# A change to a kernel

A Trainium2 kernel in raw Bass. Each change is traced through the code before it is run; then its result is given, and at the end why.

## The inputs

From the reference program:

~~~python
D_MODEL = 1024
BATCH = 1
SEQ = 256
DEPTH = 2
SSM_GROUP = 16
SSM_GROUPS = 32
SSM_WIDTH = SSM_GROUP * SSM_GROUPS
SSM_STATE = 64
N_HEADS = 8
HEAD_DIM = 64
V_DIM = 2 * HEAD_DIM
QK_WIDTH = N_HEADS * 2 * HEAD_DIM
ATTN_WIDTH = N_HEADS * V_DIM
Q_BLOCK = 128
ROPE_THETA = 10000.0
IN_COLS = SSM_WIDTH + 2 * QK_WIDTH + ATTN_WIDTH + 2 * D_MODEL
SPLITS = [SSM_WIDTH,
          SSM_WIDTH + QK_WIDTH,
          SSM_WIDTH + 2 * QK_WIDTH,
          SSM_WIDTH + 2 * QK_WIDTH + ATTN_WIDTH,
          SSM_WIDTH + 2 * QK_WIDTH + ATTN_WIDTH + D_MODEL]
D_FF = 2816
N_EXPERTS = 8
TOP_K = 2
N_DENSE = (DEPTH + 1) // 2
N_MOE = DEPTH // 2
EPS = 1e-6
SUBLN_EPS = 1e-5
kernel_name = 'hybrid_s5_diffattn_moe_trunk'
~~~

The reference program's inputs, by name, type and shape:

~~~text
x: float32 [1, 256, 1024]
positions: int32 [1, 256]
mix_norm: float32 [2, 1024]
w_in: float32 [2, 1024, 5632]
ssm_lambda_re: float32 [2, 32, 64]
ssm_lambda_im: float32 [2, 32, 64]
ssm_log_dt: float32 [2, 32]
ssm_b_re: float32 [2, 32, 64, 16]
ssm_b_im: float32 [2, 32, 64, 16]
ssm_c_re: float32 [2, 32, 16, 64]
ssm_c_im: float32 [2, 32, 16, 64]
ssm_d: float32 [2, 32, 16]
w_glu: float32 [2, 512, 512]
b_glu: float32 [2, 512]
lambda_q1: float32 [2, 64]
lambda_k1: float32 [2, 64]
lambda_q2: float32 [2, 64]
lambda_k2: float32 [2, 64]
subln: float32 [2, 128]
w_proj_ssm: float32 [2, 512, 1024]
w_proj_attn: float32 [2, 1024, 1024]
w_out: float32 [2, 1024, 1024]
ffn_norm: float32 [2, 1024]
dense_w_gate: float32 [1, 1024, 2816]
dense_w_up: float32 [1, 1024, 2816]
dense_w_down: float32 [1, 2816, 1024]
router_w: float32 [1, 1024, 8]
moe_w_gate: float32 [1, 8, 1024, 2816]
moe_w_up: float32 [1, 8, 1024, 2816]
moe_w_down: float32 [1, 8, 2816, 1024]
final_norm: float32 [1024]
~~~

## The kernel

This version passes the check below. Parts that the changes do not touch are left out, as marked.

~~~python
import math
from contextlib import ExitStack
import numpy as np
import concourse.bass as bass
from concourse import mybir
F32 = mybir.dt.float32
F32R = mybir.dt.float32r
BF16 = mybir.dt.bfloat16
I32 = mybir.dt.int32
U32 = mybir.dt.uint32
ALU = mybir.AluOpType
ACT = mybir.ActivationFunctionType
AX_X = mybir.AxisListType.X
P = 128
SEQ, D, DEPTH = 256, 1024, 2
NT = SEQ // P
# ... lines 17 to 26 left out
FF, EXPERTS = 2816, 8
FB = 256
NJ = FF // FB
# ... lines 30 to 33 left out
MAX_ROUNDS = EXPERTS + 3
# ... lines 35 to 39 left out
SEG = 33
# ... lines 41 to 69 left out
FFN_SLOTS = [("g", 0), ("u", 0)]
# ... lines 71 to 74 left out
NB = 6
ROUND_SLOTS = [(w, 0, h) for w in "gu" for h in range(2)]
# ... lines 77 to 81 left out
LAST_UP = [ROUND_AT["u" if j < NB - 1 else "gu", j, 1] for j in range(NB)]
# ... lines 83 to 128 left out
TR = []
for _l in range(DEPTH):
# ... lines 131 to 136 left out
                TR += [(_l, _w, 2 * _h), (_l, _w, 2 * _h + 1)]
    TR += [(_l, "h2", g) for g in range(4)]
    if _l == 0:
# ... lines 140 to 146 stand in the diff
    ctx = ExitStack()
    with ctx:
        here = [(nc.sbuf_base + 63) // 64 * 64]
        def at(name, shape, dt, addr):
            return nc.alloc_sbuf_tensor_at(name, list(shape), dt, offset=addr)
# ... lines 152 to 164 left out
        def sem(name):
            return ctx.enter_context(nc.semaphore(name))
# ... lines 167 to 219 left out
        a_u, a_yh, a_yl = room(4096), room(4096), room(4096)
# ... lines 221 to 229 left out
        xn = at("x_normed", [P, NT, D], F32, a_v)
# ... lines 231 to 267 left out
        aTl = at("actT_lo", [P, 2, 2, SEQ], F32R, a_yh)
# ... lines 269 to 273 left out
        bTl = at("eactT_lo", [P, 2, 4, P], F32R, a_hT + 4096)
        rawx = at("w_raw_more", [P, 1, SLOT], F32, a_tab + 8192)
        whx = [at("w_hi_more0", [P, 1, SLOT], F32R, a_rr), at("w_hi_more1", [P, 1, SLOT], F32R, a_tab + 16384)]
# ... lines 277 to 282 stand in the diff
        xnm = at("x_normed_mid", [P, NT, D], BF16, a_att + 2048)
        xnl = at("x_normed_lo", [P, NT, D], BF16, a_hT + 8192)
        ST = at("selectT", [P, SEQ], F32R, a_att + 1024)
        gfin = at("final_gain", [P, D], F32, a_u)
        outt = at("out_tok", [P, NT, D], F32, a_k)
        mp = [a_tab]
        def rt(name, shape, dt=F32):
            a = mp[0]
            mp[0] += size(shape, dt)
            return at(name, shape, dt, a)
        rw = rt("router_w", [P, KD, EXPERTS])
        rwh = rt("router_w_hi", [P, KD, EXPERTS], F32R)
        rwl = rt("router_w_lo", [P, KD, EXPERTS], F32R)
        lgT = rt("logits_by_expert", [P, SEQ])
        lg = rt("logits", [P, NT, 8])
        top = rt("top8", [P, NT, 8])
        topi = rt("top8_at", [P, NT, 8], U32)
        topf = rt("top_at_f", [P, NT, 8])
        five = rt("per_expert", [P, 1 + 2 * NT, 8])
        iota8, placed, G = five[:, 0], five[:, 1:1 + NT], five[:, 1 + NT:]
# ... lines 303 to 306 left out
        g1 = rt("gate_first", [P, NT])
        g2 = rt("gate_second", [P, NT])
        M = rt("chosen", [P, NT, 8])
        below = rt("below", [P, P], BF16)
        onesb = rt("ones_bf16", [P, P], BF16)
        Mb = rt("chosen_bf16", [P, NT, 8], BF16)
        belowf = rt("below_f", [P, P])
        ones = rt("ones", [P, P])
        cnt = rt("expert_counts", [P, 8])
        over = rt("over", [P, 8])
        overc = rt("over_cum", [P, 8])
        ohr = rt("over_round", [P, 3, 8])
        prod = rt("over_prod", [P, 3, 1 + 2 * NT, 8])
        picked = rt("over_picked", [P, 3, 1 + 2 * NT])
        placeR = rt("round_place", [P, NT, 12])
        gateR = rt("round_gate", [P, NT, 12])
        eF = rt("round_expert_f", [P, 12])
        eI = rt("round_expert", [P, 12], I32)
        rF = rt("rounds_f", [P, 2])
# ... lines 326 to 331 stand in the diff
        def su(name, shape, dt=F32):
            a = sp_[0]
# ... lines 334 to 355 left out
        def bank(b):
            return PS[:, b, :]
        s_raw = [sem(f"raw_landed{p}") for p in range(NR)]
        s_hi, s_lo, s_used = sem("w_hi_ready"), sem("w_lo_ready"), sem("w_used")
        s_x0, s_cols, s_c, s_b = sem("x_landed"), sem("columns_landed"), sem("c_landed"), sem("b_landed")
        s_lam = sem("lambda_rows_landed")
        s_gf, s_rw, s_out = sem("final_gain_landed"), sem("router_landed"), sem("out_stored")
        s_pool, s_dve, s_actc = sem("pool_step"), sem("dve_step"), sem("act_step")
        s_const = sem("constants_ready")
        s_q1, s_lams, s_lame = sem("decay_angle_ready"), sem("lambda_sums_ready"), sem("lambda_exp_ready")
        s_ang, s_trig, s_dt = sem("angles_ready"), sem("trig_ready"), sem("dt_ready")
        s_bl, s_e, s_tmz, s_tm = sem("b_powers_ready"), sem("c_powers_ready"), sem("direct_zeroed"), sem("direct_landed")
        s_u4, s_zt = sem("u_lags_landed"), sem("z_landed")
        s_of, s_ss, s_rstd, s_xn = sem("out_times_gain"), sem("norm_sum"), sem("norm_rstd_ready"), sem("x_normed_ready")
        s_gr, s_xf, s_ft = sem("gain_row_landed"), sem("x_summed"), sem("dense_down_written")
        s_tr, s_thi = sem("tr_written"), sem("tr_hi_taken")
        s_trf = [sem("tr_free_even"), sem("tr_free_odd")]
        s_acc, s_accA, s_accV = sem("acc_written"), sem("acc_taken_act"), sem("acc_taken_dve")
        s_rope = sem("roped")
        s_bu, s_buf, s_rot = sem("bu_written"), sem("bu_taken"), sem("turned_back")
        s_yc, s_yv = sem("y_products"), sem("y_taken")
        s_gsq, s_gin, s_gth, s_yg, s_ygh, s_ygl = (sem("gelu_square"), sem("gelu_inner"), sem("gelu_tanh_ready"),
                                                   sem("gelu_ready"), sem("yS_hi_ready"), sem("yS_lo_ready"))
        s_sc, s_nb, s_ex, s_w = sem("scores_written"), sem("exp_bias_ready"), sem("exp_ready"), sem("attn_w_ready")
        s_osq, s_ors, s_on = sem("o_squared"), sem("o_rstd_ready"), sem("o_normed")
        s_m = sem("m_ready")
        s_alo = sem("actT_lo_ready")
        s_gu, s_sg, s_act = sem("gate_up_written"), sem("silu_ready"), sem("act_ready")
        s_lg, s_route = sem("exp_second_ready"), sem("routed")
        s_M = sem("choices_ready")
        s_rwh, s_rwl = sem("router_w_hi_ready"), sem("router_w_lo_ready")
# ... lines 387 to 392 stand in the diff
        s_one, s_grow = sem("one_row_ready"), sem("first_gain_spread")
        s_w4, s_turn = sem("block_turn_ready"), sem("turns_ready")
        R_TR = len(ROUND_TR)
        TR0 = len(TR)
        USED_MIX, USED_FFN = 15, 2 * NJ - 1
        GU0 = NJ
        USED0, USED_ROUND = 2 * USED_MIX + USED_FFN, SEG - NB
# ... lines 400 to 403 left out
        def used(seg, i, r=None):
            if seg in (0, 2):
# ... lines 406 to 410 left out
                mine = sum(1 for k in range(i + 1) if slot_block(k)[1] != slot_block(k)[2] - 1)
                return s_used, (0 if seg == 0 else USED_MIX + USED_FFN) + mine
            if seg == 1:
                kind, j = FFN_SLOTS[i]
# ... lines 415 to 421 left out
            mine = sum(1 for k in range(i + 1) if k not in LAST_UP)
# ... lines 423 to 435 left out
        def freed(n, r=None):
            if r is None:
                return s_trf[n % 2], n // 2 + 1
            return s_trf[n % 2], r * (R_TR // 2) + (n // 2 + 1)
# ... lines 440 to 459 left out
        def act_split(act, seg, i, r=None, ahead=False):
# ... lines 461 to 477 left out
            nc.scalar.activation(split_of(seg, i)[0], raw_of(seg, i), ACT.Copy).then_inc(s_hi, 1)
        def dve_split(dve, seg, i, r=None, ahead=False):
            dve.wait_ge(s_hi, nslot(seg, i + (SEG + 1 if ahead else 1), r))
            h, l_ = split_of(seg, i)
            nc.vector.tensor_tensor(l_, raw_of(seg, i), h.bitcast(F32), ALU.subtract).then_inc(s_lo, 1)
# ... lines 483 to 492 left out
        class Own:
            def __init__(self, eng, s):
                self.eng, self.s, self.n, self.r, self.per = eng, s, 0, None, 0
            def do(self, ins):
                ins.then_inc(self.s, 1)
                self.n += 1
            def settle(self):
                if self.r is None:
# ... lines 501 to 506 stand in the diff
            stream = t["stream"]
            def load(seg, i, src, r=None, ahead=False):
# ... lines 509 to 518 left out
            def load_gain(n):
                sp.dma_start(grow[:, :], t["gain_rows"][n:n + 1, :].to_broadcast([P, D])).then_inc(s_gr, 16)
# ... lines 521 to 539 left out
            def shift_direct(l):
                sp.wait_ge(s_tmz, l + 1)
                sp.wait_ge(*freed(TR_AT[l, "tT", 0]))
# ... lines 543 to 571 left out
            sp.wait_ge(s_route, 1)
            rounds = sp.value_load(rI[0:1, 0:1], min_val=EXPERTS, max_val=MAX_ROUNDS)
# ... lines 574 to 588 left out
        def start_turns(own, l, V=nc.vector):
# ... lines 590 to 597 left out
        def double_turns(own, n, V=nc.vector, scratch=None):
# ... lines 599 to 613 left out
        def _(pool):
# ... lines 615 to 664 left out
            own.do(nc.gpsimd.tensor_copy(iota8[:, :], iotai[:, 0:8]))
            own.do(nc.gpsimd.affine_select(out=belowf[:, :], in_=belowf[:, :], compare_op=ALU.is_gt, fill=0.0,
                                           base=0, pattern=[[1, P]], channel_multiplier=-1))
            own.settle()
# ... lines 669 to 674 stand in the diff
            own = Own(act, s_actc)
            act.dma_start(grow[0:1, :], t["gain_rows"][0:1, :]).then_inc(s_gr, 16)
            act.dma_start(cols[:, :], t["columns"]).then_inc(s_cols, 16)
            act.dma_start(rows_[:, :], t["rows"].to_broadcast([P, 4 * DEPTH * HD])).then_inc(s_lam, 16)
            def norm_sum(q, c, ready, dst):
                cs = slice(c * 512, (c + 1) * 512)
                act.wait_ge(*ready)
                nc.scalar.activation(dst[:, cs], x[:, q, cs], ACT.Square, scale=D ** -0.5,
# ... lines 683 to 686 left out
            for q in range(NT):
                nc.scalar.activation(outsq[q][:, :], x[:, q, :], ACT.Square, scale=D ** -0.5,
                                     accum_out=stat[:, 2 * q:2 * q + 1]).then_inc(s_ss, 2)
            def norm_hi(l, which, groups=range(4)):
                for g in groups:
# ... lines 692 to 694 left out
                    nc.scalar.activation(hTh[:, 4 * kh:4 * kh + 4, q * P:(q + 1) * P],
                                         bank(norm_bank(l, which, g)).rearrange("p (k n) -> p k n", n=P), ACT.Copy).then_inc(s_thi, 1)
# ... lines 697 to 715 left out
            for l in range(DEPTH):
# ... lines 717 to 725 left out
                for s in range(SEG):
                    if s == 2:
                        if l:
                            act.wait_ge(s_zt, 16 * 32)
                        for q in range(2):
                            act.wait_ge(s_acc, 2 * B0 + q + 1)
                            nc.scalar.activation(uS[:, :, 2 * q:2 * q + 2, :].rearrange("p i c k -> p i (c k)"),
                                                 bank(q).rearrange("p (n i) -> p i n", i=LAGS), ACT.Copy).then_inc(s_accA, 1)
# ... lines 734 to 740 left out
                    if s in (12, 14):
                        b = 5 + (s - 12) // 2
                        for q in range(NT):
                            act.wait_ge(s_acc, 2 * (B0 + b) + q + 1)
                            nc.scalar.activation(v[:, q, (b - 5) * 512:(b - 4) * 512],
                                                 bank(2 * PAIR_OF[b] + q), ACT.Copy).then_inc(s_accA, 1)
# ... lines 747 to 763 left out
                    if 0 <= s - 17 < HEADS:
                        act.wait_ge(*freed(TR_AT[l, "o", s - 17]))
# ... lines 766 to 783 left out
                    if s == Z_LANDED_AT:
                        act.wait_ge(s_zt, 16 * 32 * (l + 1))
                        nc.scalar.activation(by_block(ySh), by_lag(zT), ACT.Copy, scale=0.5).then_inc(s_ygh, 1)
                    if s in (6, 8, 10, 12):
                        b = (s - 4) // 2
                        dst = qT if b < 3 else kT
                        for q in range(NT):
# ... lines 791 to 793 left out
                            nc.scalar.activation(dst[:, h0:h0 + 4, q * P:(q + 1) * P],
                                                 bank(4 + n % 2).rearrange("p (h n) -> p h n", h=4), ACT.Copy).then_inc(s_trf[n % 2], 1)
                    if 0 <= s - 15 < HEADS:
# ... lines 797 to 800 left out
                        for q in range(NT):
                            n, off = (q + 1) * P, q * P
                            for c in range(2):
                                src = bank(2 + c)[:, (1 - q) * 256:(1 - q) * 256 + n]
                                i = nc.scalar.activation(prob[:, c, off:off + n], src, ACT.Exp, scale=SCALE,
# ... lines 806 to 811 stand in the diff
                    if s in (28, 30):
                        for g in (s - 28, s - 27):
                            n = TR_AT[l, "mT", g]
                            act.wait_ge(s_tr, n + 1)
                            nc.scalar.activation(hTh[:, 2 * g:2 * g + 2, :],
                                                 bank(4 + n % 2).rearrange("p (k n) -> p k n", k=2), ACT.Copy,
# ... lines 818 to 825 left out
                if l == 1:
                    act.wait_ge(s_ss, 16)
                    act.dma_start(gfin[:, :], t["final_norm"].rearrange("(o d) -> o d", o=1).to_broadcast([P, D])).then_inc(s_gf, 16)
                if l == 0:
                    split_ahead(act_split, act, seg, SEG - 1)
                    for j in range(NJ):
# ... lines 832 to 835 left out
                        if j:
                            act.wait_ge(s_act, j)
# ... lines 838 to 841 left out
                        act.wait_ge(s_act, j + 1)
                        nc.scalar.activation(aTh[:, j % 2], act_t[:, :].rearrange("p (k n) -> p k n", k=2),
                                             ACT.Copy).then_inc(s_thi, 1)
# ... lines 845 to 847 left out
                    for q, c in ((0, 0), (0, 1), (1, 0)):
                        norm_sum(q, c, (s_xf, 2 * q + c + 1), outsq[q])
                    norm_hi(1, 0, [0])
                    norm_sum(1, 1, (s_xf, 4), outsq[1])
                    norm_hi(1, 0, [1, 2, 3])
            act.wait_ge(s_rw, 16)
            nc.scalar.activation(rwh[:, :, :], rw[:, :, :], ACT.Copy).then_inc(s_rwh, 1)
            for i in range(RAHEAD):
                act_split(act, 3, i, PROLOGUE)
            def hs_hi(b, g):
                nc.scalar.activation(hsh[:, 4 * g:4 * g + 4, :], b.rearrange("p (k n) -> p k n", n=P), ACT.Copy).then_inc(s_hsh, 1)
# ... lines 859 to 861 left out
            for q in range(NT):
                nc.scalar.activation(xnh[:, q, :], xn[:, q, :], ACT.Copy).then_inc(s_xh, 1)
# ... lines 864 to 869 stand in the diff
            def act_round(r, first, last=False):
                def written(name):
                    n = TR0 + ROUND_TR.index(name)
                    act.wait_ge(s_tr, r * R_TR + (n + 1))
                    return bank(4 + n % 2)
                def act_hi(j):
                    b, n = written(f"act{j}"), block_width(j)
                    nc.scalar.activation(bTh[:, j % 2, 0:n // P, :], b[:, 0:n].rearrange("p (k n) -> p k n", n=P),
                                         ACT.Copy).then_inc(s_thi, 1)
                for i in range(SEG):
                    if i in (29, 31):
                        act_hi(4 + (i - 29) // 2)
                    if i in (30, 31) and not last:
# ... lines 883 to 886 left out
                    if first and i in MID_AT:
                        q = MID_AT.index(i)
                        act.wait_ge(s_xr, q + 1)
                        nc.scalar.activation(xnm[:, q, :], xn[:, q, :], ACT.Copy).then_inc(s_xm, 1)
                    if i in (7, 13, 19, 25):
                        act_hi((i - 7) // 6)
                    if i in LAST_UP:
                        j = LAST_UP.index(i)
                        n = block_width(j)
                        act.wait_ge(s_gu, r * NB + (GU0 + j + 1))
                        act.wait_ge(s_act, r * NB + (GU0 + j))
                        nc.scalar.activation(moe_sg[:, 0:n], bank(2 + 4 * (j % 2))[:, 0:n], ACT.Silu).then_inc(s_sg, 1)
                for c in range(2):
                    if c == 0:
# ... lines 901 to 907 stand in the diff
            act_round(last_round, False, last=True)
            for k, (q, c, _) in enumerate(SCATTERS):
                norm_sum(q, c, (s_xf, 4 + k + 1), outsq[2 * q])
            act.wait_ge(s_rstd, NT * 4 + 2)
            act.wait_ge(s_of, 2)
            nc.scalar.activation(outt[:, 1, :], outt[:, 1, :], ACT.Copy, scale=rstd[:, 1:2]).then_inc(s_fin, 1)
# ... lines 914 to 916 left out
        def _(dve):
# ... lines 918 to 926 left out
            def row_scale(n, q):
                dve.wait_ge(s_rstd, NT * n + q + 1)
                own.settle()
                for c in range(2):
                    cs = slice(c * 512, (c + 1) * 512)
                    V.tensor_scalar(xn[:, q, cs], xn[:, q, cs], rstd[:, q:q + 1], None, ALU.mult).then_inc(s_xn, 1)
# ... lines 933 to 1031 left out
            def b_powers(l, part):
# ... lines 1033 to 1039 left out
                if part == 0:
# ... lines 1041 to 1043 left out
                    V.tensor_tensor(Bl[l][:, 0], x1, x2, ALU.subtract).then_inc(s_bl, 1)
# ... lines 1045 to 1085 left out
            def norm_lo(l, which, g):
                n = TR_AT[l, ("h1", "h2")[which], g]
                q, kh = g // 2, g % 2
                dve.wait_ge(s_thi, thi[0] + ((0, 2, 1, 3).index(g) if (l, which) == (0, 0) else g) + 1)
                at_ = (slice(None), slice(4 * kh, 4 * kh + 4), slice(q * P, (q + 1) * P))
                V.tensor_tensor(hTl[at_], bank(norm_bank(l, which, g)).rearrange("p (k n) -> p k n", n=P), hTh[at_].bitcast(F32),
                                ALU.subtract).then_inc(s_trf[n % 2], 1)
# ... lines 1093 to 1144 left out
            def out_block(l, b, tiles=range(NT)):
                pair, cs = PAIR_OF[b], slice(block_column(b), block_column(b) + 512)
                for q in tiles:
                    dve.wait_ge(s_acc, acc_count(l, b, q))
                    src = bank(2 * pair + q)
                    if b < WO0:
                        g_ = gs if b < PA0 else ga
# ... lines 1152 to 1168 left out
            for l in range(DEPTH):
# ... lines 1170 to 1178 left out
                for s in range(SEG):
# ... lines 1180 to 1238 left out
                    if s == Z_LANDED_AT:
                        dve.wait_ge(s_ygh, 2 * l + 1)
                        V.scalar_tensor_tensor(by_block(ySl), by_lag(zT), 0.5, by_block(ySh).bitcast(F32),
                                               ALU.mult, ALU.subtract).then_inc(s_ygl, 1)
# ... lines 1243 to 1258 left out
                    if s == 23:
                        dve.wait_ge(s_ygh, 2 * (l + 1))
                        V.scalar_tensor_tensor(by_block(ySl), by_lag(zT), 0.25, by_block(ySh).bitcast(F32), ALU.mult,
                                               ALU.subtract).then_inc(s_ygl, 1)
# ... lines 1263 to 1297 left out
                if l == 0:
                    split_ahead(dve_split, dve, seg, SEG - 1)
                    for j in range(NJ):
# ... lines 1301 to 1307 left out
                        V.tensor_tensor(act_t[:, :], sg[:, :], bank(gate_bank(j) + 1), ALU.mult).then_inc(s_act, 1)
# ... lines 1309 to 1320 left out
                        V.tensor_tensor(aTl[:, j % 2].rearrange("p k n -> p (k n)"), act_t[:, :],
                                        aTh[:, j % 2].rearrange("p k n -> p (k n)").bitcast(F32),
                                        ALU.subtract).then_inc(s_alo, 1)
                    split_ahead(dve_split, dve, 1, SEG - 2)
                    def dense_sum(q, c):
# ... lines 1326 to 1328 left out
                        i.then_inc(s_xf, 1)
# ... lines 1330 to 1342 left out
            V.tensor_tensor(rwl[:, :, :], rw[:, :, :], rwh[:, :, :].bitcast(F32), ALU.subtract).then_inc(s_rwl, 1)
            dve_split(dve, 3, 0, PROLOGUE)
            def select(first=False):
                own.settle()
                if first:
                    for q in range(NT):
                        V.tensor_scalar(S0[:, q, :], iota128[:, :], pcol[:, q:q + 1], None, ALU.is_equal).then_inc(s_S0, 1)
# ... lines 1350 to 1357 left out
            V.tensor_copy(lgT[0:EXPERTS, :], bank(4 + n % 2)[0:EXPERTS, 0:SEQ]).then_inc(s_trf[n % 2], 1)
# ... lines 1359 to 1361 left out
            dve.wait_ge(*freed(n))
# ... lines 1363 to 1369 left out
            V.tensor_tensor(ex2[:, :], top[:, :, 1], top[:, :, 0], ALU.subtract).then_inc(s_lg, 1)
# ... lines 1371 to 1395 left out
            dve.wait_ge(*freed(n))
# ... lines 1397 to 1431 left out
            V.tensor_copy(rI[:, :], rF[:, :]).then_inc(s_route, 1)
            dve.wait_ge(s_route, 1)
            rounds = dve.value_load(rI[0:1, 0:1], min_val=EXPERTS, max_val=MAX_ROUNDS)
            last_round = dve.value_load(rI[0:1, 1:2], min_val=EXPERTS - 1, max_val=MAX_ROUNDS - 1)
            def hs_lo(g):
                V.tensor_tensor(hsl[:, 4 * g:4 * g + 4, :].rearrange("p k n -> p (k n)"), bank(2 + g),
                                hsh[:, 4 * g:4 * g + 4, :].rearrange("p k n -> p (k n)").bitcast(F32),
                                ALU.subtract).then_inc(s_hsf, 1)
            for g in range(2):
                dve.wait_ge(s_hsh, g + 1)
# ... lines 1442 to 1458 stand in the diff
                own.r = r
                his = [0]
                def hi_taken(name):
                    his[0] += 1
                    assert [w for w in ROUND_TR if w[:2] != "ST"][his[0] - 1] == name
                    dve.wait_ge(s_thi, r * NB + (THI0 + his[0]))
                    return TR0 + ROUND_TR.index(name)
                def act_lo(j):
                    t, n = hi_taken(f"act{j}"), block_width(j)
                    V.tensor_tensor(bTl[:, j % 2, 0:n // P].rearrange("p k n -> p (k n)"), bank(4 + t % 2)[:, 0:n],
# ... lines 1469 to 1478 stand in the diff
                        act_lo(4 + (i - 29) // 2)
                    if i in (30, 31) and not last:
                        dve.wait_ge(s_hsh, r * 2 + (2 + i - 29))
                        hs_lo(i - 30)
                    if not last or i + RAHEAD < SEG:
                        round_split(dve_split, dve, i, r)
                    if first and i in REST_AT:
                        q = REST_AT.index(i)
                        dve.wait_ge(s_hsw, 2)
                        dve.wait_ge(s_xh, q + 1)
                        V.tensor_tensor(xn[:, q, :], xn[:, q, :], xnh[:, q, :], ALU.subtract).then_inc(s_xr, 1)
                    if first and i in LO_AT:
# ... lines 1491 to 1498 stand in the diff
                    if i == SEG // 2 and not last:
                        own.do(V.tensor_copy(pcol[:, :], placeR[:, :, bass.ds(r + 1, 1)].rearrange("p t o -> p (t o)")))
                        select()
                    if i in LAST_UP[:5] or i == 28:
                        j = LAST_UP.index(i) if i in LAST_UP else 5
                        n = block_width(j)
                        dve.wait_ge(s_sg, r * NB + (GU0 + j + 1))
                        if j == 5:
# ... lines 1507 to 1513 stand in the diff
            dve_round(0, True)
            assert own.n - base == own.per
            own.n = base
            with dve.Fori(1, rounds - 1) as r:
                dve_round(r, False)
            assert own.n - base == own.per
# ... lines 1520 to 1526 stand in the diff
                cs = slice(c * 512, (c + 1) * 512)
                V.tensor_tensor(outt[:, 1, cs], x[:, 1, cs], gfin[:, cs], ALU.mult).then_inc(s_of, 1)
# ... lines 1529 to 1533 left out
        def _(pe):
# ... lines 1535 to 1538 left out
                return mm(out, lh, rl, start=False, stop=stop)
            def tr_bank(n):
                if n >= 2:
# ... lines 1542 to 1548 stand in the diff
                for k, s in enumerate(srcs):
                    i = nc.tensor.transpose(dst[:, k * P:(k + 1) * P], s, ident[:, :])
                i.then_inc(s_tr, 1)
            def idle_products(n, b=7):
                for _ in range(n):
                    mm(bank(b)[:, 0:P], identb[:, :], maskb[:, :], start=True, stop=True)
            def to_T(l, name, n, groups=range(4)):
                for g in groups:
# ... lines 1557 to 1559 left out
                    transposes(b, [xn[:, q, k * P:(k + 1) * P] for k in range(4 * kh, 4 * kh + 4)])
# ... lines 1561 to 1581 left out
            def between(l, todo):
                for what, h in todo:
                    if what == "scores":
                        if h == 0:
                            acc_free(l, 5)
                            pe.wait_ge(*freed(TR_AT[l, "qkT", 9]))
# ... lines 1588 to 1604 left out
                    elif what == "o":
                        b = tr_bank(TR_AT[l, "o", h])
                        pe.wait_ge(*freed(TR_AT[l, "wT", h]))
# ... lines 1608 to 1625 left out
                    elif what == "bu":
                        if h == 0:
                            pe.wait_ge(s_u4, 16 * 32 * (l + 1))
                            pe.wait_ge(*freed(TR_AT[l, "bT", 2]))
                            pe.wait_ge(*freed(TR_AT[l, "bT", 3]))
# ... lines 1631 to 1672 left out
            for l in range(DEPTH):
# ... lines 1674 to 1682 left out
                for s in range(SEG - 2):
# ... lines 1684 to 1693 left out
                    if blk == U_BLOCK:
                        pe.wait_ge(*freed(TR_AT[l, "h1", 2 + h]))
# ... lines 1696 to 1699 left out
                    if blk == PA0:
                        pe.wait_ge(*freed(TR_AT[l, "oT", 3 + 4 * h]))
                    if blk == WO0:
                        pe.wait_ge(*freed(TR_AT[l, "mT", 1]))
# ... lines 1704 to 1741 left out
                pe.wait_ge(*freed(TR_AT[l, "mT", 3]))
# ... lines 1743 to 1758 left out
                if l:
                    pe.wait_ge(*freed(TR_AT[l, "h2", 3]))
                if l == 0:
                    def gate_up2(j):
                        for n, what in enumerate("gu"):
                            i_ = FFN_AT[what, j]
                            if j:
                                pe.wait_ge(s_act, j)
                            pe.wait_ge(s_lo, nslot(1, i_) + 1)
                            H, L = parts(1, i_, KD)
                            for c in range(2):
                                cs = slice(c * P, (c + 1) * P)
                                for k in range(KD):
                                    if (j, n, c, k % 4) == (0, 0, 0, 0):
                                        pe.wait_ge(*freed(TR_AT[0, "h2", 2 + k // 4]))
# ... lines 1774 to 1806 left out
            pe.wait_ge(*freed(TR_AT[1, "logitsT", 0]))
# ... lines 1808 to 1828 left out
            idle_products(12)
            pe.wait_ge(s_S0, NT)
            for g in range(2):
                for kk in range(4):
                    k = 4 * g + kk
                    for q in range(NT):
                        i = mm(bank(2 + g)[:, kk * P:(kk + 1) * P], xn[:, q, k * P:(k + 1) * P], S0[:, q, :],
                               start=(kk == 0 and q == 0), stop=(kk == 3 and q == 1))
                i.then_inc(s_hsw, 1)
            idle_products(20)
# ... lines 1839 to 1857 stand in the diff
                def up(i):
                    kind, j, h = ROUND_SLOTS[i]
                    n = 512
                    if kind[0] == "g" and h == 0:
# ... lines 1862 to 1868 stand in the diff
                        pe.wait_ge(s_hsf, r * 2 + 2)
                    pe.wait_ge(s_lo, nslot(3, i, r) + 1)
                    nk = SLOT // n
                    H, L = parts(3, i, nk)
                    for k in range(nk):
                        m = mm3(bank(2 + 4 * (j % 2) + (kind == "u"))[:, 0:n], hsh[:, nk * h + k, :], hsl[:, nk * h + k, :],
                                H[:, k, :], L[:, k, :], start=(h == 0 and k == 0), stop=(nk * h + k == KD - 1))
                    m.then_inc(s_gu if i in LAST_UP else s_used, 1)
                def turn(j):
                    b = tr_bank_r(r, f"act{j}")
                    pe.wait_ge(s_act, r * NB + (GU0 + j + 1))
                    transposes(b, [moe_act[:, k * P:(k + 1) * P] for k in range(block_width(j) // P)])
                def down(i):
# ... lines 1882 to 1888 stand in the diff
                    for c in range(2):
                        for k in range(2):
# ... lines 1891 to 1893 left out
                                    stop=(d == NJ - 1 and k == 1))
                        if (d, c) == (NJ - 1, 0):
# ... lines 1896 to 1903 stand in the diff
                    if i in (7, 13, 19, 25):
                        turn((i - 7) // 6)
                    if i == 29:
                        turn(4)
                    if i == 30 and not last:
# ... lines 1909 to 1911 left out
                    if i == 31:
                        turn(5)
                        if not last:
# ... lines 1915 to 1917 left out
                    else:
                        up(i)
# ... lines 1920 to 1926 stand in the diff
    return (10000.0 ** (-np.arange(0, HD, 2, dtype=np.float32) / HD)).astype(np.float32).reshape(1, -1)
SSM_ORDER = np.arange(SSM_W).reshape(CT, 4, 2, GCH).transpose(0, 2, 1, 3).reshape(-1)
# ... lines 1929 to 1946 left out
def ffn_slot(gate, up, down, what):
    kind, j = what
# ... lines 1949 to 1951 left out
def round_slot(gate, up, down, what):
    kind, j, h = what
    if kind == "d":
        return slot_of(down, 2 * j, 2, 0, D)
    if kind == "gu":
        last = np.concatenate([w[:, 512 * j:512 * j + block_width(j)] for w in (gate, up)], 1)
# ... lines 1958 to 1996 left out
~~~

## The check

Each version is built for the chip and then run in the instruction-level simulator with its race detector on. The run must end, and the outputs must be finite and agree with the reference within bounds. A version can fail by a data race, a semaphore race, a deadlock, NaN or inf, wrong values, a read of memory that it has not written, or a refusal by the build. The simulator fills memory that was never written with NaN and refuses most reads of bytes that still belong to an earlier tile.

## Change 1, to the kernel above

~~~diff
--- before.py
+++ after.py
@@ -140,7 +140,8 @@
         TR += [(1, _w, _h) for _j in FFN_SETUP for _part in FFN_SETUP[_j] for _w, _h in _part]
     TR += [] if _l == 0 else [(1, "logitsT", 0), (1, "logits", 0), (1, "places", 0)]
 TR_AT = {what: n for n, what in enumerate(TR)}
-ROUND_TR = ["ST0", "ST1"] + [f"act{j}" for j in range(NB)]
+ROUND_TR = [f"act{j}" for j in range(NB)]
+LAST_TR = ROUND_TR + ["ST0", "ST1"]
 def block_width(j):
     return 512 if j < NB - 1 else FF - 512 * (NB - 1)
 def trunk(nc, t):
@@ -277,6 +278,7 @@
         wlx = [at("w_lo_more0", [P, 1, SLOT], F32R, a_rr + 8192), at("w_lo_more1", [P, 1, SLOT], F32R, a_tab + 24576)]
         ysh = at("y_slots_hi", [P, D], F32R, a_yh)
         ysl = at("y_slots_lo", [P, D], F32R, a_yl)
+        yrow = at("y_slots", [P, D], F32, a_yh)
         S0 = at("select_first", [P, NT, P], F32, a_att)
         S = at("select", [P, NT, P], BF16, a_hT + 12288)
         xnh = at("x_normed_hi", [P, NT, D], BF16, a_q + 4096)
@@ -326,6 +328,16 @@
         rI = rt("rounds", [P, 2], I32)
         iota128 = rt("iota128", [P, P])
         iotai = rt("iota_int", [P, P], I32)
+        beyond = rt("beyond_first", [P, NT, 8])
+        later = rt("later_round", [P, 8])
+        at_round = rt("choice_round", [P, NT, 8])
+        at_row = rt("choice_row", [P, NT, 8])
+        mine = rt("choice_here", [P, NT, 2, NT, 8])
+        in_last = rt("choice_in_last", [P, NT, NT])
+        rowf = rt("row_f", [P, NT, NT])
+        rowd = rt("row_distance", [P, NT])
+        rowi = rt("row_number", [P, NT, NT], U32)
+        wgt = rt("row_weight", [P, NT, NT])
         pcol = rt("place_now", [P, NT])
         gcol = rt("gate_now", [P, NT])
         sp_ = [a_k]
@@ -387,6 +399,8 @@
         s_S, s_ysh, s_ysl, s_scat, s_scatv = sem("select_ready"), sem("y_hi_ready"), sem("y_lo_ready"), sem("scattered"), sem("scatter_taken")
         s_fin = sem("out_ready")
         s_y0 = sem("y_first_half_written")
+        s_yw, s_g, s_gadd, s_idx = sem("y_rows_stored"), sem("rows_fetched"), sem("rows_added"), sem("row_numbers_ready")
+        s_yz = sem("further_rows_filled")
         s_xh, s_xl = sem("x_normed_hi_ready"), sem("x_normed_pieces_ready")
         s_xr, s_xm = sem("x_normed_rest_ready"), sem("x_normed_mid_ready")
         s_S0, s_hsw, s_hsh, s_hsf = sem("first_select_ready"), sem("rows_gathered"), sem("rows_hi_taken"), sem("rows_taken")
@@ -501,6 +515,7 @@
                     self.eng.wait_ge(self.s, self.n)
                 else:
                     self.eng.wait_ge(self.s, self.r * self.per + self.n)
+        y_rows = nc.dram_tensor("y_rows", (MAX_ROUNDS, P, D), F32, kind="Internal").ap()
         block = ctx.enter_context(nc.Block())
         @block.sync
         def _(sp):
@@ -669,6 +684,60 @@
             own.do(nc.gpsimd.tensor_copy(onesb[:, :], ones[:, :]))
             own.settle()
             nc.gpsimd.tensor_copy(below[:, :], belowf[:, :]).then_inc(s_const, 1)
+            pool.wait_ge(s_route, 1)
+            G_ = nc.gpsimd
+            over_q = lambda a: a.rearrange("p (o e) -> p o e", o=1).to_broadcast([P, NT, 8])
+            own.do(G_.tensor_scalar(beyond[:, :, :], placed[:, :, :], float(P), None, ALU.is_gt))
+            own.do(G_.tensor_tensor(later[:, :], overc[:, :], iota8[:, :], ALU.subtract))
+            own.settle()
+            own.do(G_.tensor_scalar(later[:, :], later[:, :], float(EXPERTS - 1), None, ALU.add))
+            own.settle()
+            own.do(G_.tensor_tensor(at_round[:, :, :], beyond[:, :, :], over_q(later[:, :]), ALU.mult))
+            own.do(G_.tensor_scalar(at_row[:, :, :], beyond[:, :, :], -float(P), -1.0, ALU.mult, ALU.add))
+            own.settle()
+            own.do(G_.tensor_tensor(at_round[:, :, :], at_round[:, :, :], over_q(iota8[:, :]), ALU.add))
+            own.do(G_.tensor_tensor(at_row[:, :, :], at_row[:, :, :], placed[:, :, :], ALU.add))
+            own.settle()
+            own.do(G_.tensor_scalar(beyond[:, :, :], at_round[:, :, :], float(P), None, ALU.mult))
+            own.settle()
+            own.do(G_.tensor_tensor(at_row[:, :, :], at_row[:, :, :], beyond[:, :, :], ALU.add))
+            for c in range(2):
+                own.do(G_.tensor_tensor(mine[:, c, 0], over_q(iota8[:, :]), topf[:, :, c:c + 1].to_broadcast([P, NT, 8]), ALU.subtract))
+            own.settle()
+            for c in range(2):
+                own.do(G_.tensor_scalar(mine[:, c, 0], mine[:, c, 0], 0.0, None, ALU.is_equal))
+            own.settle()
+            for c in range(2):
+                own.do(G_.tensor_tensor(mine[:, c, 1], mine[:, c, 0], at_row[:, :, :], ALU.mult))
+            own.settle()
+            for c in range(2):
+                own.do(G_.tensor_tensor(mine[:, c, 0], mine[:, c, 0], at_round[:, :, :], ALU.mult))
+            own.settle()
+            for n in (4, 2, 1):
+                for c in range(2):
+                    own.do(G_.tensor_tensor(mine[:, c, :, :, 0:n], mine[:, c, :, :, 0:n], mine[:, c, :, :, n:2 * n], ALU.add))
+                own.settle()
+            for c, g_ in enumerate((g1, g2)):
+                own.do(G_.tensor_scalar(in_last[:, c, :], mine[:, c, 0, :, 0], rF[:, 1:2], None, ALU.is_equal))
+                own.do(G_.tensor_tensor(rowd[:, :] if c == 0 else rowf[:, 1, :], mine[:, 1 - c, 1, :, 0], mine[:, c, 1, :, 0], ALU.subtract))
+            own.settle()
+            for c, g_ in enumerate((g1, g2)):
+                own.do(G_.tensor_tensor(rowf[:, c, :], rowd[:, :] if c == 0 else rowf[:, 1, :], in_last[:, c, :], ALU.mult))
+                own.do(G_.tensor_tensor(wgt[:, c, :], g_[:, :], in_last[:, c, :], ALU.mult))
+            own.settle()
+            for c, g_ in enumerate((g1, g2)):
+                own.do(G_.tensor_tensor(rowf[:, c, :], rowf[:, c, :], mine[:, c, 1, :, 0], ALU.add))
+                own.do(G_.tensor_tensor(wgt[:, c, :], g_[:, :], wgt[:, c, :], ALU.subtract))
+            own.settle()
+            own.settle()
+            G_.memset(rowd[:, :], 0.0).then_inc(s_idx, 1)
+            pool.wait_ge(s_idx, 2)
+            for c in range(2):
+                for q in range(NT):
+                    if c:
+                        pool.wait_ge(s_gadd, q + 1)
+                    G_.indirect_dma_start(xn[:, q, :], None, y_rows.rearrange("r p d -> (r p) d"),
+                                          bass.IndirectOffsetOnAxis(ap=rowi[:, c, q:q + 1], axis=0)).then_inc(s_g, 16)
             norm_power(4)
         @block.scalar
         def _(act):
@@ -806,6 +875,9 @@
                                                          bias=nb[:, 2 * q + c:2 * q + c + 1],
                                                          accum_out=sm[:, 2 * q + c:2 * q + c + 1])
                         i.then_inc(s_ex, 1)
+                    if l == 1 and s in (10, 14):
+                        n = EXPERTS - 1 + (s - 10) // 2
+                        act.dma_start(y_rows[n:n + 2, :, :], t["x"].rearrange("(t p) d -> t p d", p=P)).then_inc(s_yz, 16)
                     if s == 22:
                         act.wait_ge(s_yg, l + 1)
                         nc.scalar.activation(by_block(ySh), by_lag(zT), ACT.Copy, scale=0.25).then_inc(s_ygh, 1)
@@ -864,6 +936,7 @@
             for g in range(2):
                 act.wait_ge(s_hsw, g + 1)
                 hs_hi(bank(2 + g), g)
+            act.wait_ge(s_yz, 32)
             act.wait_ge(s_route, 1)
             rounds = act.value_load(rI[0:1, 0:1], min_val=EXPERTS, max_val=MAX_ROUNDS)
             last_round = act.value_load(rI[0:1, 1:2], min_val=EXPERTS - 1, max_val=MAX_ROUNDS - 1)
@@ -901,7 +974,12 @@
                         act.wait_ge(s_y0, r + 1)
                     else:
                         act.wait_ge(s_used, r * USED_ROUND + (USED0 + USED_ROUND))
-                    nc.scalar.activation(ysh[:, c * 512:(c + 1) * 512], bank(c), ACT.Copy).then_inc(s_ysh, 1)
+                    if c == 0 and not first:
+                        act.wait_ge(s_yw, r * 16)
+                    nc.scalar.activation((ysh if last else yrow)[:, c * 512:(c + 1) * 512], bank(c), ACT.Copy).then_inc(s_ysh, 1)
+                if not last:
+                    act.wait_ge(s_ysh, r * 2 + 4)
+                    act.dma_start(y_rows[bass.ds(r, 1), :, :].rearrange("o p d -> (o p) d"), yrow[:, :]).then_inc(s_yw, 16)
             act_round(0, True)
             with act.Fori(1, rounds - 1) as r:
                 act_round(r, False)
@@ -1442,17 +1520,21 @@
                 hs_lo(g)
             for i in range(1, RAHEAD):
                 dve_split(dve, 3, i, PROLOGUE)
-            own.do(V.memset(gcol[:, :], 0.0))
-            own.do(V.memset(ST[:, :].bitcast(F32), 0.0))
-            own.settle()
-            V.memset(ysh[:, :].bitcast(F32), 0.0).then_inc(s_ysh, 2)
-            V.memset(ysl[:, :].bitcast(F32), 0.0).then_inc(s_ysl, 2)
-            def scattered(r, last=False):
+            V.memset(gcol[:, :], 0.0).then_inc(s_ysh, 2)
+            dve.wait_ge(s_ysh, 2)
+            def scattered():
+                dve.wait_ge(s_gadd, 4)
                 for k, (q, c, b) in enumerate(SCATTERS):
-                    dve.wait_ge(s_scat, r * 4 + (k + 1))
+                    dve.wait_ge(s_scat, k + 1)
                     V.scalar_tensor_tensor(x[:, q, c * 512:(c + 1) * 512], bank(b), gcol[:, q:q + 1],
-                                           x[:, q, c * 512:(c + 1) * 512], ALU.mult, ALU.add).then_inc(s_xf if last else s_scatv, 1)
-            own.per = 3
+                                           x[:, q, c * 512:(c + 1) * 512], ALU.mult, ALU.add).then_inc(s_xf, 1)
+            def add_rows(c):
+                for q in range(NT):
+                    dve.wait_ge(s_g, 16 * (2 * c + q + 1))
+                    if c:
+                        dve.wait_ge(s_gadd, q + 1)
+                    V.scalar_tensor_tensor(x[:, q, :], xn[:, q, :], wgt[:, c, q:q + 1], x[:, q, :], ALU.mult, ALU.add).then_inc(s_gadd, 1)
+            own.per = 2
             base = own.n
             THI0 = thi[0]
             def dve_round(r, first, last=False):
@@ -1469,10 +1551,15 @@
                                     bTh[:, j % 2, 0:n // P].rearrange("p k n -> p (k n)").bitcast(F32),
                                     ALU.subtract).then_inc(s_trf[t % 2], 1)
                 for i in range(SEG):
-                    if i == 3:
-                        scattered(r)
+                    if last and i == 5:
+                        dve.wait_ge(s_idx, 1)
+                        dve.wait_ge(s_yw, r * 16)
+                        V.tensor_copy(rowi[:, :, :], rowf[:, :, :]).then_inc(s_idx, 1)
+                    if last and i in (10, 20):
+                        add_rows(i // 10 - 1)
+                    if last and i == SEG - 1:
                         for q in range(NT):
-                            n = TR0 + ROUND_TR.index(f"ST{q}")
+                            n = TR0 + LAST_TR.index(f"ST{q}")
                             dve.wait_ge(s_tr, r * R_TR + (n + 1))
                             V.tensor_copy(ST[:, q * P:(q + 1) * P], bank(4 + n % 2)[:, 0:P]).then_inc(s_trf[n % 2], 1)
                     if i in (29, 31):
@@ -1491,8 +1578,7 @@
                         q = LO_AT.index(i)
                         dve.wait_ge(s_xm, q + 1)
                         V.tensor_tensor(xnl[:, q, :], xn[:, q, :], xnm[:, q, :], ALU.subtract).then_inc(s_xl, 1)
-                    if i == 4:
-                        dve.wait_ge(s_scatv, r * 4 + 4)
+                    if last and i == 4:
                         own.do(V.tensor_copy(gcol[:, :], gateR[:, :, bass.ds(r, 1)].rearrange("p t o -> p (t o)")))
                     if i in (7, 13, 19, 25):
                         act_lo((i - 7) // 6)
@@ -1507,7 +1593,7 @@
                             dve.wait_ge(s_tr, r * R_TR + (TR0 + ROUND_TR.index("act4") + 1))
                         ups = bank(3 + 4 * (j % 2)) if j < NB - 1 else bank(2 + 4 * (j % 2))[:, n:2 * n]
                         V.tensor_tensor(moe_act[:, 0:n], moe_sg[:, 0:n], ups[:, 0:n], ALU.mult).then_inc(s_act, 1)
-                for c in range(2):
+                for c in range(2 if last else 0):
                     dve.wait_ge(s_ysh, r * 2 + (2 + c + 1))
                     V.tensor_tensor(ysl[:, c * 512:(c + 1) * 512], bank(c), ysh[:, c * 512:(c + 1) * 512].bitcast(F32),
                                     ALU.subtract).then_inc(s_ysl, 1)
@@ -1520,7 +1606,7 @@
             own.n = base
             dve_round(last_round, False, last=True)
             own.settle()
-            scattered(rounds, last=True)
+            scattered()
             dve.wait_ge(s_gf, 16)
             dve.wait_ge(s_xf, 4 + 4)
             for c in range(2):
@@ -1542,7 +1628,7 @@
                     pe.wait_ge(*freed(n - 2))
                 return bank(4 + n % 2)
             def tr_bank_r(r, name):
-                n = TR0 + ROUND_TR.index(name)
+                n = TR0 + LAST_TR.index(name)
                 pe.wait_ge(*freed(n - 2, r))
                 return bank(4 + n % 2)
             def transposes(dst, srcs):
@@ -1839,19 +1925,20 @@
             pe.wait_ge(s_route, 1)
             rounds = pe.value_load(rI[0:1, 0:1], min_val=EXPERTS, max_val=MAX_ROUNDS)
             last_round = pe.value_load(rI[0:1, 1:2], min_val=EXPERTS - 1, max_val=MAX_ROUNDS - 1)
-            def scatter(r, last=False):
+            def scatter():
+                pe.wait_ge(*freed(TR0 + LAST_TR.index("ST1"), last_round))
+                pe.wait_ge(*freed(TR0 + LAST_TR.index("ST0"), last_round))
                 for c in range(2):
                     cs = slice(c * 512, (c + 1) * 512)
                     two = [(slice(q * P, (q + 1) * P), bank(b)) for q, c_, b in SCATTERS if c_ == c]
-                    pe.wait_ge(s_ysh, r * 2 + (c + 1))
+                    pe.wait_ge(s_ysh, last_round * 2 + (2 + c + 1))
                     if c:
-                        if last:
-                            idle_products(10, b=4)
-                        pe.wait_ge(s_ysl, r * 2 + 2)
+                        idle_products(10, b=2)
+                        pe.wait_ge(s_ysl, 2)
                     for tk, b in two:
                         mm(b, ST[:, tk], ysh[:, cs], start=True, stop=False)
                     if c == 0:
-                        pe.wait_ge(s_ysl, r * 2 + 1)
+                        pe.wait_ge(s_ysl, 1)
                     for tk, b in two:
                         mm(b, ST[:, tk], ysl[:, cs], start=False, stop=True).then_inc(s_scat, 1)
             def pe_round(r, last=False):
@@ -1862,7 +1949,7 @@
                         if j == 0:
                             pe.wait_ge(s_hsf, r * 2 + 1)
                         elif j == 1:
-                            pe.wait_ge(s_scatv, r * 4 + 2)
+                            pe.wait_ge(s_act, r * NB + GU0)
                         else:
                             pe.wait_ge(s_act, r * NB + (GU0 + j - 1))
                     if (kind, j, h) == ("g", 0, 1):
@@ -1882,7 +1969,7 @@
                     d = ROUND_SLOTS[i][1]
                     j = d // 2
                     if d == 0:
-                        pe.wait_ge(s_scatv, r * 4 + 4)
+                        pe.wait_ge(s_ysh, r * 2 + 2)
                     pe.wait_ge(s_lo, nslot(3, i, r) + 1)
                     pe.wait_ge(*freed(TR0 + ROUND_TR.index(f"act{j}"), r))
                     H, L = parts(3, i, 2)
@@ -1896,8 +1983,7 @@
                             m.then_inc(s_y0, 1)
                     m.then_inc(s_used, 1)
                 for i in range(SEG):
-                    if i == 3:
-                        scatter(r)
+                    if last and i == SEG - 1:
                         for q in range(NT):
                             b = tr_bank_r(r, f"ST{q}")
                             mm(b[:, 0:P], S[:, q, :], identb[:, :], start=True, stop=True).then_inc(s_tr, 1)
@@ -1920,7 +2006,7 @@
             with pe.Fori(0, rounds - 1) as r:
                 pe_round(r)
             pe_round(last_round, last=True)
-            scatter(rounds, last=True)
+            scatter()
 def by_chunk(a, n):
     return a.reshape(DEPTH, n, P).transpose(2, 0, 1)
 def inv_freq():
~~~

### Trace

1. Hunks in order.
- `ROUND_TR` drops ST0/ST1; `LAST_TR` appends them at indices 6 and 7. `R_TR` goes from 8 to 6.
- `yrow` is F32 at `a_yh`, the same bytes as `ysh`.
- Small router-area tiles are added (`beyond` to `wgt`), about 550 bytes.
- New semaphores: `s_yw, s_g, s_gadd, s_idx, s_yz`. New DRAM `y_rows` has 11 x 128 rows.
- Pool computes rows and weights after `s_route`, then issues four gathers into `xn`.
- ACT fills `y_rows` 7..10 in layer 1 and waits `s_yz` 32. It stores `yrow` every round but the last.
- DVE: the `ysh`, `ysl` and `ST` memsets go, `scattered` runs once, `add_rows` is new, `own.per` is 2, and ST copies and `ysl` are last-round only.
- PE: ST products move to i = 32 of the last round, scatter runs once, and the waits on `s_scatv` change to `s_act` and `s_ysh`.

2. Transpose counts. With six entries a round, `freed` adds 3 per parity per round. For act0 in round r, `freed(TR0-2, r)` asks 3r + (TR0-2)//2 + 1. The preceding act4 supplies 3(r-1) + (TR0+4)//2 + 1, the same number. ST0 in the last round asks for `freed(TR0+4)`, act4's release, and ST1 for act5's. DVE waits `s_tr` at 6r+TR0+7 and +8. PE has then issued TR0+6r+6 transposes before ST0. These counts agree.

3. Can i = 32 deadlock? PE needs act_lo(4) and act_lo(5), which DVE issues at i = 29 and 31. DVE at i = 32 waits only for the ST products, and its split of slot 32 was issued ahead. PE issues the ST products before `down(32)`. No cycle appears. S was last written at i = 16 of the preceding round, and `not last` keeps it intact.

4. `s_ysh`. The gcol memset gives 2. Round 0 gives 3 and 4, and ACT waits `r * 2 + 4` = 4 before its store. Round 3 ends at 10 = 3*2+4. PE's first down product waits 2 in round 0, and in round r waits 2r+2, the copies of round r-1. ACT cannot copy before the memset, because the down products need act_lo, which follows `dve.wait_ge(s_ysh, 2)`. `s_ysl` now starts at 0 and is waited at 1 and 2.

5. Is `yrow` overwritten while its store reads it? Round r waits `s_yw` at 16r, which covers all r earlier stores. Each store is issued only after that wait, so one store at most is in flight on `s_yw`. The last round's `ysh` copy takes the same wait.

6. `own.per`. The gcol copy left ordinary rounds, so 3 becomes 2, with pcol and, by subtraction, one in `select`; its body is left out. In the last round gcol waits at `last_round*2 + base + 1`, which is what was issued.

7. PSUM after the removed waits. `g` of j = 1 uses bank 6, and `s_act` at r*6+GU0 covers the preceding round's j = 5. Banks 0 and 1 are covered by step 4. The final scatter's c = 1 pair waits `s_ysl` 2, after DVE's reads of both y banks. `idle_products(10, b=2)` hits a bank whose j = 4 reads are settled by turn(4)'s wait on `s_act`. The bank numbers in SCATTERS are left out.

8. Pool arithmetic. A choice with placed 130 gives beyond 1, row 130-1-128 = 1, and round overc+7, so the first overflow lands in round 8. Rows are round*128 + row. For a choice in the last round the row becomes the other choice's and the weight g - g = 0. Each dependent pair has `own.settle()` between it, and all operands are SBUF, which GPSIMD may touch. `placed`, `overc`, `g1` and `g2` are written in left-out lines.

9. Are gathered DRAM rows written? Rounds 0..last-1 are stored, and DVE waits `s_yw` at 16*last before giving `s_idx`. Rows 7..10 carry x beforehand, and ACT waits 32 on `s_yz` for both fills before any store. That wait takes the full total, so the sharing there is harmless.

10. `xn` as the gather destination: its first-round readers end in `s_xh`, `s_xm` and `s_hsw`, all waited by DVE, and Pool follows through `s_idx` 2. `s_idx` itself is ordered: Pool's increment, DVE's wait of 1, DVE's increment, Pool's wait of 2.

11. `s_g`. Pool runs c = 0: q = 0 issues a gather with `.then_inc(s_g, 16)`, then q = 1 issues another at once, because `if c: pool.wait_ge(...)` is skipped. Both are in flight on one semaphore. DVE's `add_rows(0)` does `dve.wait_ge(s_g, 16 * (2 * c + q + 1))`, that is 16, then reads `xn[:, 0, :]`. What makes the first 16 belong to gather 0? The Trainium skill's DMA page says a DMA's engines finish independently and post single increments, that with two DMAs sharing a semaphore the lower threshold can be reached partly by the later one's increments, and that each in-flight slot needs its own semaphore. Issue order on Pool's queue does not close it.

12. Is there another wait between? DVE reaches `add_rows(0)` at i = 10, having given `s_idx` at i = 5. Neither `s_gadd` nor anything else in that path waits on gather 0 alone. Mixed increments, such as 10 from gather 0 and 6 from gather 1, satisfy 16. For c = 1, Pool waits `s_gadd` 1 and 2, so gather 2 may start while gather 1 is still landing. DVE's adds can also release both later gathers before DVE waits 48 at i = 20, which repeats the ambiguity. The waits for 32 and 64 are totals of what has been issued; 16 and 48 are not.

13. Contrast in the kernel: raw slots have `raw_landed{p}` each, and the lag loads are waited as a whole 16*32. `s_g` is the one printed stream with an intermediate threshold under two outstanding DMAs.

14. Weighing. Counts, banks, aliasing and row arithmetic close on the printed lines. What remains open is `s_g` at 16 (and 48), met by increments of different gathers. It exists in every run, whatever the routing, and a detector working on ordering should report it there. The consequent unordered read of `xn` is the second face of the same fault. The forecast is a semaphore race; the doubt is whether two gathers on one Pool queue are taken as completing in order.

Verdict before the run: it fails with a semaphore race (chance of passing: 33 in 100).

### Result

The version failed with a semaphore race.

~~~text
SemaphoreRace: DVE (I-4982) waits for semaphore $183 rows_fetched >= 16, which can be met by Pool (I-1530) (incremented it to 16) and also by Pool (I-1533) (incremented it to 32): on hardware the wait may pass after either.
~~~

## Trying a fix

Step 11 found it: the message's wait `rows_fetched >= 16` is DVE's `s_g` wait in `add_rows(0)`; Pool's I-1530 (to 16) and I-1533 (to 32) are the gathers for q = 0 and 1. Each half of `xn` needs its own semaphore, which also mends the wait for 48.

~~~diff
--- before.py
+++ after.py
@@ -400,5 +400,6 @@
         s_fin = sem("out_ready")
         s_y0 = sem("y_first_half_written")
-        s_yw, s_g, s_gadd, s_idx = sem("y_rows_stored"), sem("rows_fetched"), sem("rows_added"), sem("row_numbers_ready")
+        s_yw, s_gadd, s_idx = sem("y_rows_stored"), sem("rows_added"), sem("row_numbers_ready")
+        s_g = [sem(f"rows_fetched{q}") for q in range(NT)]
         s_yz = sem("further_rows_filled")
         s_xh, s_xl = sem("x_normed_hi_ready"), sem("x_normed_pieces_ready")
@@ -738,5 +739,5 @@
                         pool.wait_ge(s_gadd, q + 1)
                     G_.indirect_dma_start(xn[:, q, :], None, y_rows.rearrange("r p d -> (r p) d"),
-                                          bass.IndirectOffsetOnAxis(ap=rowi[:, c, q:q + 1], axis=0)).then_inc(s_g, 16)
+                                          bass.IndirectOffsetOnAxis(ap=rowi[:, c, q:q + 1], axis=0)).then_inc(s_g[q], 16)
             norm_power(4)
         @block.scalar
@@ -1531,5 +1532,5 @@
             def add_rows(c):
                 for q in range(NT):
-                    dve.wait_ge(s_g, 16 * (2 * c + q + 1))
+                    dve.wait_ge(s_g[q], 16 * (c + 1))
                     if c:
                         dve.wait_ge(s_gadd, q + 1)
~~~

Each `s_g[q]` now counts two gathers. The second is issued after `s_gadd` reaches q + 1, which follows DVE's wait for 16, so 16 and 32 are both full totals of what was issued. One more semaphore is used. The remaining risk is a second fault behind this one: the left-out `SCATTERS` banks, the reuse of `xn`, or the gathered values, none of which the first run confirmed. Chance of passing: 82 in 100.

The patched version passed the check.

The pass confirms, for the checker, that per-slot counts remove the race and that the banks, the reuse of `xn` and the gathered values hold; the patched version was not run on a chip. It cures the fault: each `s_g[q]` has one gather outstanding. No wait is added, the two gathers of one c may still overlap, and nothing of the change is given up. The wait for 32 was unsound too, and the same patch mends it.

## Why change 1 failed

The rule comes from the message and from the Trainium skill's DMA page: engines finish independently, so with two DMAs on one semaphore the lower threshold can be filled partly by the later one. Nothing protected these lines before the change, because the gathers are new with it.

A run on a chip could go wrong: the add could read partly landed rows of `xn`. The page records such stale reads on trn2; for this kernel, not run.

The trace in hindsight. The forecast was right. Step 11 decided it, finding threshold 16 under two outstanding gathers; step 12 ruled out another wait. Step 12 is false where it says that 32 is the total of what has been issued, and step 14 repeats this by naming only 16 and 48: the first add raises `s_gadd` to 1, which lets Pool issue the c = 1 gather for q = 0 while DVE still waits for 32, so that gather's increments can fill 32 before the q = 1 gather has landed.

Step 6's `own.per` rested on the left-out body of `select`, step 7 on left-out SCATTERS, step 8 on left-out writers. Step 14 is therefore also false where it says that counts, banks and row arithmetic "close on the printed lines".

The pass of the patched version settles, for the checker, the doubts on counts, banks and `y_rows`; step 14's doubt about in-order completion on Pool's queue is settled by the message.

To carry over. When a change adds several DMAs on one semaphore, list at each wait every DMA that may add to it before it passes, including one that an earlier step can release while the wait is pending. An increment that the threshold does not count is safe if it is ordered after the wait, or after the increments that the wait counts. If it is ordered after neither, give each in-flight slot its own semaphore, or add a wait that orders the DMAs.
